# Transformer block: latent attention, mixing branches, gated merge and squared-ReLU feed-forward

A Trainium2 kernel in Tile, and a series of changes to it. Each change is traced through the code, then its result is given.

The kernel splits most fp32 matrix operands into a high and a low float32r part and forms three products per tile with `mm3`; the TensorE instructions keep program order through `InOrder`. Attention, the spatial, conv and pool branches, the gated merge and the output projection come first, and the projection's result is normalised and transposed into `hh_` and `hl_`. The first four `w1` blocks are multiplied directly in the two `early` loops, and the rest in pairs through sums and differences of blocks held in `hsum` and `S4`. Activations go to 32 `u` tiles, from which `second()` accumulates the left half of the output in four `acc` banks and the final loop the right half in `acc2`. Tagged buffers in `wp`, `us` and `mm` rotate, and the scheduler orders reads, writes and slot reuse from the tiles each instruction touches.

## The kernel

This version passes the check below.

~~~python
import math
from contextlib import ExitStack
import numpy as np
import concourse.bass as bass
import concourse.tile as tile
from concourse import mybir
from concourse.masks import make_identity
F32 = mybir.dt.float32
F32R = mybir.dt.float32r
I32 = mybir.dt.int32
AF = mybir.ActivationFunctionType
ALU = mybir.AluOpType
AX = mybir.AxisListType
PSUM = bass.MemoryType.PSUM
P = 128
S = 512
NT = S // P
D = 1024
KD = D // P
H = 4
DN, DR, DV = 64, 32, 64
DQ = DN + DR
QR, KVR = 256, 128
NA = QR + KVR + DR
SGW = 256
DFF = 4096
NFF = DFF // P
EPS = 1e-6
WINDOWS = (2, 4, 8, 16)
WARM = 8
TWO_PI = 2.0 * math.pi
def _pieces(v, bits):
    out = []
    for b in bits:
        if b is None or v == 0.0:
            out.append(float(np.float32(v)))
            v = 0.0
            continue
        m, e = math.frexp(v)
        c = math.ldexp(round(math.ldexp(m, b)), e - b)
        out.append(c)
        v -= c
    return out
def _centred(v):
    return v - TWO_PI * round(v / TWO_PI)
_C0 = dict(gpre=KD, invf=16)
_C1 = dict(gateb=32, qn=2, kvn=1, convw=6, pscale=2, invw=2, invc=32, sgb=256, lng=256, lnb=256, sgw=512)
def _cols(spec):
    at, o = {}, 0
    for k, n in spec.items():
        at[k] = (o, o + n)
        o += n
    return at, o
C0, NC0 = _cols(_C0)
C1, NC1 = _cols(_C1)
LINE = 64
def lines(n):
    return -(-n // LINE) * LINE
def build(ctx, tc, d, out):
    nc = tc.nc
    DVE, POOL = nc.vector, nc.gpsimd
    class InOrder:
        def __init__(self, engine, on):
            self.engine, self.on = engine, on
        def __getattr__(self, name):
            op = getattr(self.engine, name)
            def issue(*a, **k):
                ins = op(*a, **k)
                if self.on:
                    tc.keep_in_program_order(ins)
                return ins
            return issue
    PE, ACT = InOrder(nc.tensor, True), InOrder(nc.scalar, False)
    def f(t):
        return t.bitcast(F32)
    const = ctx.enter_context(tc.tile_pool(name="const", bufs=1))
    wp = ctx.enter_context(tc.tile_pool(name="wp", bufs=1))
    def load(src, n=1024):
        raw = wp.tile([P, 1024], F32, tag="raw", name="raw", bufs=3)
        nc.sync.dma_start(raw[:, :n], src)
        return raw
    def split_w(raw, n=1024):
        hi = wp.tile([P, 1024], F32R, tag="wh", name="wh", bufs=5)
        lo = wp.tile([P, 1024], F32R, tag="wl", name="wl", bufs=5)
        ACT.copy(hi[:, :n], raw[:, :n])
        DVE.tensor_tensor(lo[:, :n], raw[:, :n], f(hi)[:, :n], ALU.subtract)
        return hi, lo
    def weights(src, n=1024):
        return split_w(load(src, n), n)
    def mm3(ps, lhs, rhs, start, stop, more=False):
        k = dict(skip_group_check=more)
        PE.matmul(ps, lhs[0], rhs[0], start=start, stop=False, **k)
        PE.matmul(ps, lhs[0], rhs[1], start=False, stop=False, **k)
        PE.matmul(ps, lhs[1], rhs[0], start=False, stop=stop, **k)
    def sl(pair, *ix):
        return pair[0][ix], pair[1][ix]
    def rsqrt(dst, src, n):
        POOL.tensor_tensor(dst, src, nhalf[:, :n], ALU.pow)
    c0 = const.tile([P, NC0], F32, name="c0")
    pos = const.tile([P, NT], I32, name="pos")
    POOL.dma_start(pos, d["pos"])
    ident = const.tile([P, P], F32, name="ident")
    make_identity(nc, ident)
    ones = const.tile([P, P], F32, name="ones")
    POOL.memset(ones, 1.0)
    nhalf = const.tile([P, 8], F32, name="nhalf")
    POOL.memset(nhalf, -0.5)
    warm = const.tile([P, P], F32, name="warm")
    DVE.memset(warm, 0.0)
    const.tile([P, 16], F32, name="fill")
    act0 = const.tile([P, 1], F32, name="act0")
    ACT.copy(act0, warm[:, :1])
    mask = const.tile([P, P], F32, name="mask")
    POOL.memset(mask, 0.0)
    POOL.affine_select(out=mask, in_=mask, compare_op=ALU.is_ge, fill=-3.0e38, base=0,
                       pattern=[[-1, P]], channel_multiplier=1)
    def k0(n):
        return c0[:, C0[n][0]:C0[n][1]]
    def k1(n):
        return c1[:, C1[n][0]:C1[n][1]]
    s1 = ctx.enter_context(ExitStack())
    zp = s1.enter_context(tc.tile_pool(name="zp", bufs=1))
    outs = s1.enter_context(tc.tile_pool(name="outs", bufs=1))
    gp = s1.enter_context(tc.tile_pool(name="gp", bufs=1))
    mm = ctx.enter_context(tc.tile_pool(name="mm", bufs=8, space=PSUM))
    def bank(name):
        return mm.tile([P, 512], F32, tag="mm", name=name)
    ps = bank("warm")
    for _ in range(WARM):
        PE.matmul(ps[:, :P], warm, warm, start=True, stop=True)
    zh = zp.tile([P, KD, S], F32R, name="zh")
    zl = zp.tile([P, KD, S], F32R, name="zl")
    z = (zh, zl)
    rbc = zp.tile([P, S], F32, name="rbc")
    rx = zp.tile([P, lines(NT)], F32, name="rx")[:, :NT]
    cs = zp.tile([P, 2, NT, 16], F32, name="cs")
    c1 = zp.tile([P, lines(NC1)], F32, name="c1")[:, :NC1]
    def halves(name):
        return [outs.tile([P, 2, S], F32R, name=f"{name}{c}") for c in "hl"]
    aT, bT, cT, dT = halves("a"), halves("b"), halves("c"), halves("d")
    s2 = ExitStack()
    st = s2.enter_context(tc.tile_pool(name="st", bufs=1, reuse_waits="tile"))
    groups = ((0, 1), (1, 2), (2, 4), (4, 6), (6, 8))
    xts, was = [], []
    for a, b in groups:
        xt = st.tile([P, 2, S], F32, tag="xT", name="xT", bufs=4)
        if a == 0:
            nc.sync.dma_start(xt[:, 0, :S // 2], d["xT"][:, 0, :S // 2])
            nc.sync.dma_start(c0, d["c0"])
        else:
            nc.sync.dma_start(xt[:, :b - a, :], d["xT"][:, a:b, :])
        xts.append(xt)
        wa = st.tile([P, 2, NA], F32, tag="wA", name="wA", bufs=3)
        nc.sync.dma_start(wa[:, :b - a, :], d["wA"][:, a:b, :])
        was.append(wa)
        if a == 0:
            nc.sync.dma_start(xt[:, 0, S // 2:], d["xT"][:, 0, S // 2:])
    wv = [load(d["wV"][i]) for i in range(2)]
    wah = st.tile([P, KD, NA], F32R, name="wah")
    wal = st.tile([P, KD, NA], F32R, name="wal")
    cos, sin = cs[:, 0], cs[:, 1]
    def rope_tables():
        n2, n1 = 2.0 ** 22, 2.0 ** 11
        c_a, c_b, c_c = _pieces(TWO_PI, (12, 12, None))
        ph = _pieces(_centred(n2), (11, 11, None))
        th = _pieces(_centred(n1), (11, 11, None))
        def small(name, dt=F32):
            return st.tile([P, NT, 16], dt, name=name)
        posf = st.tile([P, NT], F32, name="posf")
        DVE.tensor_copy(posf, pos)
        ang, ii = small("ang"), small("ii", I32)
        kn, km, kk_, sres, lres = small("kn"), small("km"), small("kk"), small("sres"), small("lres")
        DVE.tensor_tensor(ang, posf.unsqueeze(2).broadcast_to([P, NT, 16]),
                          k0("invf").unsqueeze(1).broadcast_to([P, NT, 16]), ALU.mult)
        def rint(dst, src, scale):
            DVE.tensor_scalar(ii, src, scale, None, ALU.mult)
            DVE.tensor_copy(dst, ii)
        def fma(dst, a, c, b):
            DVE.scalar_tensor_tensor(dst, a, c, b, ALU.mult, ALU.add)
        rint(kn, ang, 1.0 / n2)
        fma(ang, kn, -n2, ang)
        rint(km, ang, 1.0 / n1)
        fma(lres, km, -n1, ang)
        DVE.tensor_scalar(sres, km, th[0], None, ALU.mult)
        fma(sres, kn, ph[0], sres)
        rint(kk_, sres, 1.0 / TWO_PI)
        fma(sres, kk_, -c_a, sres)
        fma(sres, kk_, -c_b, sres)
        fma(sres, km, th[1], sres)
        fma(sres, kn, ph[1], sres)
        fma(sres, kk_, -c_c, sres)
        fma(sres, km, th[2], sres)
        fma(sres, kn, ph[2], sres)
        rint(kk_, lres, 1.0 / TWO_PI)
        fma(lres, kk_, -c_a, lres)
        fma(lres, kk_, -c_b, lres)
        fma(lres, kk_, -c_c, lres)
        DVE.tensor_tensor(sres, sres, lres, ALU.add)
        rint(kk_, sres, 1.0 / TWO_PI)
        fma(sres, kk_, -c_a, sres)
        fma(sres, kk_, -c_b, sres)
        fma(sres, kk_, -c_c, sres)
        top = 3.1415925
        DVE.tensor_scalar(sres, sres, top, -top, ALU.min, ALU.max)
        DVE.scalar_tensor_tensor(lres, sres, -1.0, sres, ALU.mult, ALU.max)
        DVE.tensor_scalar(lres, lres, -1.0, 0.5 * math.pi, ALU.mult, ALU.add)
        return lres, sres
    psA = [bank("psA") for _ in range(NT)]
    for (a, b), xt, wa in zip(groups, xts, was):
        if a == 1:
            angles = rope_tables()
        for k in range(a, b):
            g = k0("gpre")[:, k:k + 1]
            if k == 0:
                DVE.tensor_copy(wah[:, k, :], wa[:, k - a, :])
            for c in (slice(0, S // 2), slice(S // 2, S)) if k == 0 else (slice(0, S),):
                ACT.activation(zh[:, k, c], xt[:, k - a, c], AF.Copy, scale=g)
                ins = DVE.scalar_tensor_tensor(zl[:, k, c], xt[:, k - a, c], g, f(zh)[:, k, c], ALU.mult, ALU.subtract)
                if k == 0:
                    tc.keep_in_program_order(ins)
            if k:
                ACT.copy(wah[:, k, :], wa[:, k - a, :])
            DVE.tensor_tensor(wal[:, k, :], wa[:, k - a, :], f(wah)[:, k, :], ALU.subtract)
            for i, (zz, ww) in enumerate(((zh, wah), (zl, wah), (zh, wal))):
                for t in range(NT):
                    PE.matmul(psA[t][:, :NA], zz[:, k, t * P:(t + 1) * P], ww[:, k, :],
                              start=k == 0 and i == 0, stop=k == KD - 1 and i == 2)
    wv = [split_w(w) for w in wv]
    ssx = st.tile([P, NT], F32, name="ssx")
    for t in range(NT):
        xk = st.tile([P, D], F32, tag="xk", name="xk", bufs=3)
        nc.sync.dma_start(xk, d["x"][t * P:(t + 1) * P, :])
        ACT.activation(xk, xk, AF.Square, accum_out=ssx[:, t:t + 1])
    ACT.on = True
    ACT.activation(cos, angles[0], AF.Sin)
    ACT.activation(sin, angles[1], AF.Sin)
    DVE.tensor_scalar(ssx, ssx, 1.0 / D, EPS, ALU.mult, ALU.add)
    rsqrt(rx, ssx, NT)
    dg = gp.tile([P, S], F32, tag="g", name="dg", bufs=6)
    for t in range(NT):
        DVE.tensor_scalar(dg[:, t * P:(t + 1) * P], ident, rx[:, t:t + 1], None, ALU.mult)
    nc.sync.dma_start(c1, d["c1"])
    s2.close()
    s3 = ExitStack()
    sp = s3.enter_context(tc.tile_pool(name="sp", bufs=1, reuse_waits="tile"))
    bp = s3.enter_context(tc.tile_pool(name="bp", bufs=1, reuse_waits="tile"))
    def split(dst, j, src):
        ACT.copy(dst[0][:, j, :], src)
        DVE.tensor_tensor(dst[1][:, j, :], src, f(dst[0])[:, j, :], ALU.subtract)
    ahead = {}
    def feature_block(name, i):
        w = ahead.pop((name, i), None) or weights(d[name][i])
        ps = bank("fb")
        for k in range(KD):
            mm3(ps, sl(w, slice(None), slice(k * P, (k + 1) * P)), sl(z, slice(None), k, slice(None)), k == 0, k == KD - 1)
        return ps
    def branches():
        gv = bp.tile([P, NT, SGW], F32, name="gv")
        mv = bp.tile([P, NT, 2], F32, name="mv")
        rv = bp.tile([P, NT], F32, name="rv")
        wsg = bp.tile([P, 4, P], F32, name="wsg")
        wpo = bp.tile([P, 2, P], F32, name="wpo")
        for t in range(NT):
            ps = bank("sgv")
            for k in range(KD):
                mm3(ps[:, :SGW], sl(z, slice(None), k, slice(t * P, (t + 1) * P)),
                    sl(wv[k // 4], slice(None), slice((k % 4) * SGW, (k % 4 + 1) * SGW)), k == 0, k == KD - 1)
            ACT.activation(gv[:, t, :], ps[:, :SGW], AF.Gelu_apprx_tanh, scale=rx[:, t:t + 1])
            bs = bp.tile([P, 6], F32, tag="bs", name="bs", bufs=2)
            DVE.bn_stats(bs, gv[:, t, :])
            DVE.bn_aggr(mv[:, t, :], bs)
            yield
        POOL.affine_select(out=wsg, in_=k1("sgw").rearrange("p (g t) -> p g t", g=4), compare_op=ALU.is_ge,
                           fill=0.0, base=0, pattern=[[0, 4], [1, P]], channel_multiplier=-1)
        POOL.memset(wpo, 0.0)
        for g in range(4):
            o = (g % 2) * 64
            nc.sync.dma_start(wpo[o:o + 64, g // 2, o:o + 64], d["wpool"][g])
        def scaled(dst, i):
            DVE.tensor_tensor(dst, feature_block("wF", i), rbc, ALU.mult)
        def tmp(name, n=S):
            return bp.tile([P, 528], F32, tag=name, name=name)[:, :n]
        us_ = []
        for j in range(2):
            u = bp.tile([P, S], F32, tag="po", name="gu", bufs=2)
            scaled(u, j)
            ACT.activation(u, u, AF.Gelu_apprx_tanh)
            us_.append(u)
            yield
            if j:
                continue
            DVE.tensor_scalar(rv, mv[:, :, 1], EPS, None, ALU.add)
            rsqrt(rv, rv, NT)
            for t in range(NT):
                DVE.tensor_scalar(gv[:, t, :], gv[:, t, :], mv[:, t, 0:1], rv[:, t:t + 1], ALU.subtract, ALU.mult)
                DVE.tensor_tensor(gv[:, t, :], gv[:, t, :], k1("lng"), ALU.mult)
                DVE.tensor_tensor(gv[:, t, :], gv[:, t, :], k1("lnb"), ALU.add)
        def spatial():
            for j in range(2):
                ps = bank("sg")
                for n in range(NT):
                    for gg in range(2):
                        g = 2 * j + gg
                        PE.matmul(ps[gg * 64:(gg + 1) * 64, n * P:(n + 1) * P], gv[:, n, g * 64:(g + 1) * 64], wsg[:, g, :],
                                  start=True, stop=True)
                s = tmp("s")
                DVE.tensor_tensor(s.rearrange("p (n t) -> p n t", n=NT), ps.rearrange("p (n t) -> p n t", n=NT),
                                  k1("sgb")[:, j * P:(j + 1) * P].unsqueeze(1).broadcast_to([P, NT, P]), ALU.add)
                DVE.tensor_tensor(s, us_[j], s, ALU.mult)
                split(bT, j, s)
        def mix(j, po):
            ps = bank("pm")
            PE.matmul(ps, wpo[:, j, :], po, start=True, stop=True)
            sc = k1("pscale")[:, j:j + 1]
            ACT.activation(dT[0][:, j, :], ps, AF.Copy, scale=sc)
            DVE.scalar_tensor_tensor(dT[1][:, j, :], ps, sc, f(dT[0])[:, j, :], ALU.mult, ALU.subtract)
        pooled = []
        for j in range(2):
            pp = tmp("zc", S + 16)
            POOL.memset(pp[:, :16], 0.0)
            scaled(pp[:, 16:], 8 + j)
            if j == 0:
                spatial()
            src, sums, w = pp, [], 1
            while w < WINDOWS[2 * j + 1]:
                dst = tmp(("u", "s")[len(sums) % 2], S + 16)
                a = 2 * w - 1
                DVE.tensor_tensor(dst[:, a:], src[:, a:], src[:, a - w:S + 16 - w], ALU.add)
                sums.append(dst)
                src, w = dst, 2 * w
            po = bp.tile([P, S], F32, tag="po", name="po", bufs=2)
            for gg in range(2):
                r = slice(gg * 64, (gg + 1) * 64)
                sw = sums[-2 + gg]
                DVE.scalar_tensor_tensor(po[r], sw[r, 16:], k1("invw")[r, j:j + 1], pp[r, 16:], ALU.mult, ALU.subtract)
                DVE.tensor_tensor(po[r, :16], sw[r, 16:32], k1("invc")[r, j * 16:(j + 1) * 16], ALU.mult)
                DVE.tensor_tensor(po[r, :16], po[r, :16], pp[r, 16:32], ALU.subtract)
            pooled.append(po)
            yield
        cw = k1("convw")
        for j in range(2):
            zc = tmp("zc", S + 2)
            xin, y = tmp("u"), tmp("s")
            POOL.memset(zc[:, :2], 0.0)
            scaled(xin, 2 + 3 * j)
            yield
            scaled(zc[:, 2:], 3 + 3 * j)
            mix(j, pooled[j])
            DVE.tensor_tensor(zc[:, 2:], zc[:, 2:], xin, ALU.mult)
            DVE.tensor_scalar(y, zc[:, 0:S], cw[:, j * 3:j * 3 + 1], None, ALU.mult)
            for k in (1, 2):
                DVE.scalar_tensor_tensor(y, zc[:, k:k + S], cw[:, j * 3 + k:j * 3 + k + 1], y, ALU.mult, ALU.add)
            yield
            bg = tmp("u")
            scaled(bg, 4 + 3 * j)
            DVE.tensor_tensor(y, y, bg, ALU.mult)
            split(cT, j, y)
            yield
    def gate(b, i):
        ps = feature_block("wG", 4 * b + i)
        g = gp.tile([P, S], F32, tag="g", name="g", bufs=6)
        DVE.tensor_tensor(g, ps, rbc, ALU.mult)
        return g
    gates = []
    def merge(b):
        for i, g in enumerate(gates):
            ACT.activation(g, g, AF.Sigmoid, bias=k1("gateb")[:, i * 8 + b:i * 8 + b + 1])
        w = weights(d["wB"][b])
        prev = None
        for i, br in ((1, bT), (2, cT), (3, dT), (0, aT)):
            g = gates[i]
            ps = bank("y")
            for k in range(2):
                mm3(ps, sl(w, slice(None), slice((2 * i + k) * P, (2 * i + k + 1) * P)),
                    sl(br, slice(None), k, slice(None)), k == 0, k == 1)
            DVE.tensor_tensor(g, g, ps, ALU.mult)
            if prev is not None:
                DVE.tensor_tensor(g, g, prev, ALU.add)
            prev = g
        ACT.copy(mh[:, b, :], prev)
        DVE.tensor_tensor(ml[:, b, :], prev, f(mh)[:, b, :], ALU.subtract)
        gates.clear()
    others = branches()
    done = object()
    def other():
        if next(others, done) is done and len(gates) < 4:
            gates.append(gate(0, len(gates)))
    s3a = ExitStack()
    ap_ = s3a.enter_context(tc.tile_pool(name="ap", bufs=1, reuse_waits="tile"))
    cA = ap_.tile([P, NT, NA], F32, name="cA")
    ssc = ap_.tile([P, 2, NT], F32, name="ssc")
    rc = ap_.tile([P, 2, NT], F32, name="rc")
    sq = ap_.tile([P, QR], F32, name="sq")
    for t in range(NT):
        ACT.activation(sq, psA[t][:, :QR], AF.Square, accum_out=ssc[:, 0, t:t + 1])
        ACT.activation(sq[:, :KVR], psA[t][:, QR:QR + KVR], AF.Square, accum_out=ssc[:, 1, t:t + 1])
    ahead["wF", 0] = weights(d["wF"][0])
    wq = weights(d["uq"], 2 * H * DQ)
    wk = weights(d["ukv"], H * (DN + DV))
    DVE.tensor_tensor(rc[:, 0], rx, rx, ALU.mult)
    for j, n in enumerate((QR, KVR)):
        DVE.tensor_tensor(ssc[:, j], ssc[:, j], rc[:, 0], ALU.mult)
        DVE.tensor_scalar(ssc[:, j], ssc[:, j], 1.0 / n, EPS, ALU.mult, ALU.add)
    rsqrt(rc.rearrange("p a t -> p (a t)"), ssc.rearrange("p a t -> p (a t)"), 2 * NT)
    for j in range(2):
        DVE.tensor_tensor(rc[:, j], rc[:, j], rx, ALU.mult)
    for t in range(NT):
        ACT.activation(cA[:, t, :QR], psA[t][:, :QR], AF.Copy, scale=rc[:, 0, t:t + 1])
        DVE.tensor_scalar(cA[:, t, QR:QR + KVR], psA[t][:, QR:QR + KVR], rc[:, 1, t:t + 1], None, ALU.mult)
        DVE.tensor_scalar(cA[:, t, QR + KVR:], psA[t][:, QR + KVR:NA], rx[:, t:t + 1], None, ALU.mult)
    def rope(x1, x2, cos, sin, tmp):
        a, b, c, e = tmp
        DVE.tensor_tensor(a, x1, cos, ALU.mult)
        DVE.tensor_tensor(b, x2, sin, ALU.mult)
        DVE.tensor_tensor(c, x2, cos, ALU.mult)
        DVE.tensor_tensor(e, x1, sin, ALU.mult)
        DVE.tensor_tensor(x1, a, b, ALU.subtract)
        DVE.tensor_tensor(x2, c, e, ALU.add)
    def rtmp():
        return [ap_.tile([P, 4, 16], F32, tag=f"rt{j}", name=f"rt{j}", bufs=2) for j in range(4)]
    rope(cA[:, :, NA - 32:NA - 16], cA[:, :, NA - 16:], cos, sin, rtmp())
    other()
    other()
    psr = bank("psr")
    for t in range(NT):
        PE.matmul(psr[:, t * P:(t + 1) * P], ones, dg[:, t * P:(t + 1) * P], start=True, stop=True)
    DVE.tensor_copy(rbc, psr)
    other()
    other()
    def transposed(dst, src, scale):
        ps = bank("tr")
        for t in range(NT):
            PE.transpose(ps[:, t * P:(t + 1) * P], src(t), ident)
        ACT.activation(dst[0], ps, AF.Copy, scale=scale)
        DVE.scalar_tensor_tensor(dst[1], ps, scale, f(dst[0]), ALU.mult, ALU.subtract)
    cq, ck = cT, sl(dT, slice(None), 0, slice(None))
    for j in range(2):
        transposed(sl(cq, slice(None), j, slice(None)), lambda t: cA[:, t, j * P:(j + 1) * P], k1("qn")[:, j:j + 1])
    transposed(ck, lambda t: cA[:, t, QR:QR + P], k1("kvn"))
    qT = [[sp.tile([DQ, S], F32R, name=f"q{c}{h}") for c in "hl"] for h in range(H)]
    kT = [[sp.tile([DQ, S], F32R, name=f"k{c}{h}") for c in "hl"] for h in range(H)]
    def split_rows(dst, rows, src):
        ACT.copy(dst[0][rows, :], src)
        DVE.tensor_tensor(dst[1][rows, :], src, f(dst[0])[rows, :], ALU.subtract)
    v = sp.tile([P, NT, H * DV], F32, name="v")
    ACT.on = False
    other()
    ps = bank("kr")
    for t in range(NT):
        PE.transpose(ps[:DQ, t * P:(t + 1) * P], cA[:, t, NA - DQ:], ident)
    for h in range(H):
        split_rows(kT[h], slice(DN, DQ), ps[DN:DQ, :])
    q = ap_.tile([P, NT, H * DQ], F32, name="q")
    qr = q[:, :, H * DN:].rearrange("p t (h e) -> p t h e", h=H)
    for t in range(NT):
        ps = bank("q")
        for k in range(2):
            mm3(ps[:, :H * DQ], sl(cq, slice(None), k, slice(t * P, (t + 1) * P)),
                sl(wq, slice(None), slice(k * H * DQ, (k + 1) * H * DQ)), k == 0, k == 1)
        ACT.copy(q[:, t], ps[:, :H * DQ])
        rope(qr[:, t, :, :16], qr[:, t, :, 16:],
             cos[:, t].unsqueeze(1).broadcast_to([P, H, 16]), sin[:, t].unsqueeze(1).broadcast_to([P, H, 16]), rtmp())
    for j in range(2):
        ps = bank("kn")
        mm3(ps, sl(wk, slice(None), slice(j * P, (j + 1) * P)), ck, True, True)
        split_rows(kT[2 * j], slice(0, DN), ps[:DN, :])
        split_rows(kT[2 * j + 1], slice(0, DN), ps[DN:, :])
    for t in range(NT):
        ps = bank("v")
        mm3(ps[:, :H * DV], sl(ck, slice(None), slice(t * P, (t + 1) * P)), sl(wk, slice(None), slice(H * DN, 512)), True, True)
        ACT.copy(v[:, t, :], ps[:, :H * DV])
    other()
    for j in range(3):
        ps = bank("qT")
        for t in range(NT):
            PE.transpose(ps[:, t * P:(t + 1) * P], q[:, t, j * P:(j + 1) * P], ident)
        if j < 2:
            split_rows(qT[2 * j], slice(0, DN), ps[:DN, :])
            split_rows(qT[2 * j + 1], slice(0, DN), ps[DN:, :])
        else:
            for h in range(H):
                split_rows(qT[h], slice(DN, DQ), ps[h * DR:(h + 1) * DR, :])
    other()
    s3a.close()
    scale = DQ ** -0.5
    s3c = ExitStack()
    tp = s3c.enter_context(tc.tile_pool(name="tp", bufs=1, reuse_waits="tile"))
    po, sums, held = {}, {}, {}
    def scores(t, h):
        n = (t + 1) * P
        if h == 0:
            sums[t] = tp.tile([P, H], F32, tag="sums", name="sums", bufs=2)
        ps = bank("s")
        wide = max(n, 2 * P)
        mm3(ps[:, :wide], sl(qT[h], slice(None), slice(t * P, n)), sl(kT[h], slice(None), slice(0, wide)), True, True)
        DVE.tensor_tensor(ps[:, t * P:n], ps[:, t * P:n], mask, ALU.add)
        m = tp.tile([P, 2], F32, tag="m", name="m", bufs=3)
        DVE.reduce_max(m[:, 0:1], ps[:, :n], axis=AX.X)
        DVE.tensor_scalar(m[:, 1:2], m[:, 0:1], -scale, None, ALU.mult)
        p = tp.tile([P, S], F32, tag="p", name="p", bufs=3)
        ACT.activation(p[:, :n], ps[:, :n], AF.Exp, bias=m[:, 1:2], scale=scale, accum_out=sums[t][:, h:h + 1])
        held[t, h] = p
    def turn(t, h):
        p, n = held.pop((t, h)), (t + 1) * P
        ps = bank("pT")
        for j in range(t + 1):
            PE.transpose(ps[:, j * P:(j + 1) * P], p[:, j * P:(j + 1) * P], ident)
        pT = tp.tile([P, S], F32, tag="pT", name="pT", bufs=3)
        ACT.copy(pT[:, :n], ps[:, :n])
        held[t, h] = pT
    def values(t, h):
        pT = held.pop((t, h))
        if h == 0:
            po[t] = bank("po")
        for j in range(t + 1):
            PE.matmul(po[t][:, h * DV:(h + 1) * DV], pT[:, j * P:(j + 1) * P], v[:, j, h * DV:(h + 1) * DV],
                      start=j == 0, stop=j == t)
        if h == H - 1:
            r = tp.tile([P, H], F32, tag="rs", name="rs", bufs=2)
            DVE.reciprocal(r, sums[t])
            o = tp.tile([P, H, DV], F32, tag="o", name="o", bufs=2)
            DVE.tensor_tensor(o, po[t][:, :H * DV].rearrange("p (h e) -> p h e", h=H),
                              r.unsqueeze(2).broadcast_to([P, H, DV]), ALU.mult)
            held[t] = o
    def heads(t):
        o = held.pop(t).rearrange("p h e -> p (h e)")
        ps = bank("oT")
        for j in range(2):
            PE.transpose(ps[:, j * P:(j + 1) * P], o[:, j * P:(j + 1) * P], ident)
        src = ps[:, :2 * P].rearrange("p (j q) -> p j q", j=2)
        dst = sl(aT, slice(None), slice(None), slice(t * P, (t + 1) * P))
        ACT.copy(dst[0], src)
        DVE.tensor_tensor(dst[1], src, f(aT[0])[:, :, t * P:(t + 1) * P], ALU.subtract)
    steps = [(t, h) for t in reversed(range(NT)) for h in range(H)]
    for i in range(len(steps) + 6):
        if i < len(steps):
            scores(*steps[i])
        if i % 2 == 0:
            other()
        if 0 <= i - 2 < len(steps):
            turn(*steps[i - 2])
        if 0 <= i - 4 < len(steps):
            values(*steps[i - 4])
        if 0 <= i - 6 < len(steps) and steps[i - 6][1] == H - 1:
            heads(steps[i - 6][0])
    for _ in others:
        pass
    s3c.close()
    s3.close()
    right = dict(side="right")
    TOP = 20
    xp = ctx.enter_context(tc.tile_pool(name="xp", bufs=1, reuse_waits="tile", **right))
    x1 = xp.tile([P, NT, D], F32, name="x1")
    r2 = xp.tile([P, TOP], F32, name="r2")[:, :NT]
    mp = ctx.enter_context(ExitStack())
    mpool = mp.enter_context(tc.tile_pool(name="mp", bufs=1, reuse_waits="tile", **right))
    mh = mpool.tile([P, KD, S], F32R, name="mh")
    ml = mpool.tile([P, KD, S], F32R, name="ml")
    mT = (mh, ml)
    gmix = mpool.tile([P, D], F32, name="gmix")
    gffn = mpool.tile([P, D], F32, name="gffn")
    for b in range(KD):
        while len(gates) < 4:
            gates.append(gate(b, len(gates)))
        merge(b)
    nc.sync.dma_start(gmix, d["gmix"].partition_broadcast(P))
    nc.sync.dma_start(gffn, d["gffn"].partition_broadcast(P))
    for t in range(NT):
        nc.sync.dma_start(x1[:, t, :], d["x"][t * P:(t + 1) * P, :])
    s1.close()
    HK, HS = KD // 2, S // 2
    hs = ExitStack()
    hp_ = hs.enter_context(tc.tile_pool(name="hp", bufs=1, reuse_waits="tile"))
    hp_.tile([P, 8], F32, name="shift")
    hh_ = hp_.tile([P, KD, S], F32R, name="hh")
    hl_ = hp_.tile([P, KD, S], F32R, name="hl")
    h2 = (hh_, hl_)
    hsum = [hp_.tile([P, 3, HK, HS], F32R, name=f"hs{c}") for c in "hl"]
    ws = ExitStack()
    wk_ = ws.enter_context(tc.tile_pool(name="wk", bufs=1, reuse_waits="tile"))
    yg = wk_.tile([P, NT, D], F32, name="yg")
    stt = wk_.tile([P, NT, 4], F32, name="stt")
    def norm_scale(dst, tmp, a, b):
        DVE.tensor_scalar(tmp, b, a, 1.0 / D, ALU.add, ALU.mult)
        rsqrt(dst, tmp, 1)
    def ff1(j, w, ps, lo, hi):
        for k in range(KD):
            mm3(ps[:, lo:hi], sl(w, slice(None), slice(k * P, (k + 1) * P)), sl(h2, slice(None), k, slice(lo, hi)),
                k == 0, k == KD - 1)
    def turn_h(t):
        pts = []
        for j in range(2):
            pt = bank("tr2").rearrange("p (k q) -> p k q", k=4)
            for k in range(4):
                PE.transpose(pt[:, k, :], yg[:, t, (4 * j + k) * P:(4 * j + k + 1) * P], ident)
            dst = sl(h2, slice(None), slice(4 * j, 4 * j + 4), slice(t * P, (t + 1) * P))
            ACT.copy(dst[0], pt)
            DVE.tensor_tensor(dst[1], pt, f(hh_)[:, 4 * j:4 * j + 4, t * P:(t + 1) * P], ALU.subtract)
            pts.append(pt)
        if t >= NT // 2:
            r = slice((t - NT // 2) * P, (t - NT // 2 + 1) * P)
            v = wk_.tile([P, 3, HK, P], F32, tag="sv", name="sv", bufs=2)
            v1, v2, v3 = (v[:, c] for c in range(3))
            DVE.tensor_tensor(v3, f(hh_)[:, :HK, r], pts[0], ALU.subtract)
            DVE.tensor_tensor(v3, v3, f(hl_)[:, :HK, r], ALU.add)
            DVE.tensor_copy(v1, pts[0])
            DVE.tensor_tensor(v1, v1, pts[1], ALU.add)
            DVE.tensor_tensor(v2, pts[1], v3, ALU.subtract)
            for c in (slice(0, 1), slice(1, 3)):
                ACT.copy(hsum[0][:, c, :, r], v[:, c])
                DVE.tensor_tensor(hsum[1][:, c, :, r], v[:, c], f(hsum[0])[:, c, :, r], ALU.subtract)
        sq = wk_.tile([P, D], F32, tag="sq", name="sq", bufs=2)
        ACT.activation(sq, x1[:, t, :], AF.Square, accum_out=stt[:, t, 3:4])
        DVE.tensor_scalar(stt[:, t, 3:4], stt[:, t, 3:4], 1.0 / D, EPS, ALU.mult, ALU.add)
        DVE.reciprocal(r2[:, t:t + 1], stt[:, t, 3:4])
    for hf in range(2):
        wo = [weights(d["wO"][hf, c]) for c in range(4)]
        for t in range(NT):
            ps = bank("wo")
            for k in range(KD):
                mm3(ps, sl(mT, slice(None), k, slice(t * P, (t + 1) * P)),
                    sl(wo[k // 2], slice(None), slice((k % 2) * 512, (k % 2 + 1) * 512)), k == 0, k == KD - 1)
            cols = slice(hf * 512, (hf + 1) * 512)
            sq = wk_.tile([P, D], F32, tag="sq", name="sq", bufs=2)
            ACT.activation(sq[:, :512], ps, AF.Square, accum_out=stt[:, t, hf:hf + 1])
            DVE.tensor_tensor(yg[:, t, cols], ps, gmix[:, cols], ALU.mult)
            if hf == 0:
                DVE.tensor_scalar(stt[:, t, 0:1], stt[:, t, 0:1], D * EPS, None, ALU.add)
                continue
            if t:
                turn_h(t - 1)
            norm_scale(stt[:, t, 2:3], stt[:, t, 3:4], stt[:, t, 0:1], stt[:, t, 1:2])
            for c in (slice(0, 512), slice(512, D)):
                DVE.scalar_tensor_tensor(x1[:, t, c], yg[:, t, c], stt[:, t, 2:3], x1[:, t, c], ALU.mult, ALU.add)
                DVE.tensor_tensor(yg[:, t, c], x1[:, t, c], gffn[:, c], ALU.mult)
    EARLY = 4
    early = []
    for j in range(EARLY):
        if j == EARLY - 1:
            turn_h(NT - 1)
        w, ps = weights(d["w1"][j]), bank("z")
        ff1(j, w, ps, 0, HS)
        early.append((j, w, ps))
    ws.close()
    mp.close()
    up = ctx.enter_context(tc.tile_pool(name="up", bufs=1, reuse_waits="tile", **right))
    u = [up.tile([P, S], F32, name=f"u{j}") for j in range(NFF)]
    sst = up.tile([P, 64], F32, name="sst")[:, :4 * NT].rearrange("p (t c) -> p t c", c=4)
    us = ctx.enter_context(tc.tile_pool(name="us", bufs=3, reuse_waits="tile", **right))
    acc = [bank("acc") for _ in range(NT)]
    pend = []
    def usplit(j):
        uh = us.tile([P, S], F32R, tag="uh", name="uh")
        ul = us.tile([P, S], F32R, tag="ul", name="ul")
        ACT.copy(uh, u[j])
        DVE.tensor_tensor(ul, u[j], f(uh), ALU.subtract)
        return uh, ul
    def ff2(dst, j, w, us_, t, first=0, last=NFF - 1):
        mm3(dst[t], sl(us_, slice(None), slice(t * P, (t + 1) * P)), sl(w, slice(None), slice((j % 2) * 512, (j % 2 + 1) * 512)),
            j == first, j == last)
    w2 = {}
    def second():
        j, us_ = pend.pop(0)
        if j % 2 == 0:
            w2[0] = weights(d["w2"][0, j // 2])
        for t in range(NT):
            ff2(acc, j, w2[0], us_, t)
    def finish(j):
        ACT.activation(u[j], u[j], AF.Relu)
        ACT.activation(u[j], u[j], AF.Square)
        pend.append((j, usplit(j)))
    s4 = [x.rearrange("p (k t) -> p k t", k=2) for x in u[-2:]]
    for k, x in zip((0, 2), s4):
        a, b = slice(HK + k, HK + k + 2), slice(k, k + 2)
        DVE.tensor_tensor(x, f(hh_)[:, a, :HS], f(hsum[0])[:, 1, b], ALU.subtract)
        DVE.tensor_tensor(x, x, f(hl_)[:, a, :HS], ALU.add)
        DVE.tensor_tensor(x, x, f(hsum[1])[:, 1, b], ALU.subtract)
    for j, w, ps in early:
        ff1(j, w, ps, HS, S)
        ACT.activation(u[j], ps, AF.Relu)
        ACT.activation(u[j], u[j], AF.Square)
        pend.append((j, usplit(j)))
        if j:
            second()
    for k, x in zip((0, 2), s4):
        q = sl(h2, slice(None), slice(k, k + 2), slice(HS, S))
        ACT.copy(q[0], x)
        DVE.tensor_tensor(q[1], x, f(q[0]), ALU.subtract)
    A11, A12, A22, S4 = (sl(h2, slice(None), k, t) for k, t in
                         ((slice(0, HK), slice(0, HS)), (slice(HK, KD), slice(0, HS)), (slice(HK, KD), slice(HS, S)),
                          (slice(0, HK), slice(HS, S))))
    S1, S2, S3 = (sl(hsum, slice(None), c) for c in range(3))
    fx = hs.enter_context(tc.tile_pool(name="fx", bufs=1, reuse_waits="tile"))
    B1, B2 = slice(0, 512), slice(512, 1024)
    def small():
        return fx.tile([P, HS], F32, tag="x", name="x", bufs=5)
    def part(ps, w, at, a, first):
        for k in range(HK):
            mm3(ps[:, :HS], sl(w, slice(None), slice(at + k * P, at + (k + 1) * P)), sl(a, slice(None), k),
                first and k == 0, k == HK - 1, not first)
    for j in range(EARLY, NFF, 2):
        g, h = u[j], u[j + 1]
        left, rght = load(d["w1"][j]), load(d["w1"][j + 1])
        w = split_w(left)
        w22 = split_w(rght[:, B2], 512)
        DVE.tensor_tensor(left[:, B1], rght[:, B1], left[:, B1], ALU.subtract)
        DVE.tensor_tensor(rght[:, B1], rght[:, B2], rght[:, B1], ALU.subtract)
        DVE.tensor_tensor(rght[:, B2], rght[:, B2], left[:, B1], ALU.subtract)
        DVE.tensor_tensor(left[:, B2], left[:, B2], rght[:, B2], ALU.subtract)
        wl = split_w(left)
        wr = split_w(rght)
        pa, pb = bank("pa"), bank("pb")
        part(pa, w, 0, A11, True)
        x1_ = small()
        ACT.copy(x1_, pa[:, :HS])
        part(pb, w, 512, A12, True)
        DVE.tensor_tensor(g[:, :HS], pb[:, :HS], x1_, ALU.add)
        pc = bank("pc")
        part(pc, wl, 0, S1, True)
        x5 = small()
        ACT.copy(x5, pc[:, :HS])
        part(pa, wr, 512, S2, False)
        x2 = small()
        ACT.copy(x2, pa[:, :HS])
        pd = bank("pd")
        part(pd, wl, 512, A22, True)
        second()
        part(pc, w22, 0, S4, False)
        DVE.tensor_tensor(h[:, :HS], pc[:, :HS], x2, ALU.add)
        part(pa, wr, 0, S3, False)
        x3 = small()
        ACT.copy(x3, pa[:, :HS])
        DVE.tensor_tensor(g[:, HS:], pd[:, :HS], x3, ALU.add)
        DVE.tensor_tensor(h[:, HS:], x3, x5, ALU.add)
        while len(pend) > 0:
            second()
        finish(j)
        finish(j + 1)
    while pend:
        second()
    hs.close()
    lp = ctx.enter_context(tc.tile_pool(name="lp", bufs=1, reuse_waits="tile"))
    gpost = lp.tile([P, D], F32, name="gpost")
    nc.sync.dma_start(gpost, d["gpost"].partition_broadcast(P))
    fo = lp.tile([P, NT, 512], F32, name="fo")
    for t in range(NT):
        sq = lp.tile([P, S], F32, tag="r", name="r", bufs=2)
        ACT.activation(sq, acc[t], AF.Square, scale=r2[:, t:t + 1], accum_out=sst[:, t, 0:1])
        DVE.tensor_scalar(sst[:, t, 0:1], sst[:, t, 0:1], D * EPS, None, ALU.add)
        DVE.scalar_tensor_tensor(fo[:, t, :], acc[t], r2[:, t:t + 1], gpost[:, :512], ALU.mult, ALU.mult)
    acc2 = [bank("acc2") for _ in range(NT)]
    LAST = 6
    held = []
    for j in range(NFF):
        if j % 2 == 0:
            w = weights(d["w2"][1, j // 2])
        us_ = usplit(j) if j < NFF - LAST else None
        if us_ is None:
            uh = lp.tile([P, S], F32R, name=f"luh{j}")
            ul = lp.tile([P, S], F32R, name=f"lul{j}")
            ACT.copy(uh, u[j])
            DVE.tensor_tensor(ul, u[j], f(uh), ALU.subtract)
            held.append((j, w, (uh, ul)))
        else:
            for t in range(NT):
                ff2(acc2, j, w, us_, t)
    for t in range(NT):
        for j, w, us_ in held:
            ff2(acc2, j, w, us_, t)
        sq = lp.tile([P, S], F32, tag="r", name="r", bufs=2)
        f2 = lp.tile([P, D], F32, tag="f2", name="f2", bufs=2)
        ACT.activation(sq, acc2[t], AF.Square, scale=r2[:, t:t + 1], accum_out=sst[:, t, 1:2])
        norm_scale(sst[:, t, 2:3], sst[:, t, 3:4], sst[:, t, 0:1], sst[:, t, 1:2])
        DVE.scalar_tensor_tensor(f2[:, 512:], acc2[t], r2[:, t:t + 1], gpost[:, 512:], ALU.mult, ALU.mult)
        DVE.scalar_tensor_tensor(f2[:, :512], fo[:, t, :], sst[:, t, 2:3], x1[:, t, :512], ALU.mult, ALU.add)
        nc.sync.dma_start(out[t * P:(t + 1) * P, :512], f2[:, :512])
        DVE.scalar_tensor_tensor(f2[:, 512:], f2[:, 512:], sst[:, t, 2:3], x1[:, t, 512:], ALU.mult, ALU.add)
        nc.sync.dma_start(out[t * P:(t + 1) * P, 512:], f2[:, 512:])
def layout(i):
    a = {k: np.asarray(v)[0] for k, v in i.items()}
    x = a["x"]
    wi = a["w_in"]
    o = np.cumsum([0, QR, KVR, DR, SGW, SGW, 256, 256, 256, 256])
    c = lambda v: np.ascontiguousarray(v)
    def kp(w):
        return w.reshape(-1, P, w.shape[1]).transpose(1, 0, 2)
    def blocks(w):
        k, n = w.shape
        return w.reshape(k // P, P, n // P, P).transpose(2, 1, 0, 3).reshape(n // P, P, -1)
    def pairs(w):
        k = w.shape[0]
        return c(w.reshape(k // 256, 2, P, 2, 512).transpose(3, 0, 2, 1, 4).reshape(2, k // 256, P, 1024))
    col = lambda v: v.reshape(-1, P).T
    every = lambda v: np.broadcast_to(v.reshape(1, -1), (P, v.size))
    g = {}
    g["xT"] = c(kp(x.T))
    g["x"] = c(x)
    g["pos"] = c(a["positions"].reshape(NT, P).T)
    g["wA"] = c(kp(wi[:, :NA]))
    g["wV"] = c(kp(wi[:, o[4]:o[5]]).reshape(P, 2, 1024).transpose(1, 0, 2))
    wx, wb, wc = (blocks(wi[:, o[n]:o[n + 1]]) for n in (5, 6, 7))
    g["wF"] = c(np.stack([*blocks(wi[:, o[3]:o[4]]), wx[0], wc[0], wb[0], wx[1], wc[1], wb[1], *blocks(wi[:, o[8]:o[9]])]))
    gb = blocks(wi[:, o[9]:]).reshape(4, 8, P, 1024).transpose(1, 0, 2, 3)
    g["wG"] = c(gb.reshape(32, P, 1024))
    br = np.concatenate([a["w_br_mla"], a["w_br_sg"], a["w_br_conv"], a["w_br_pool"]], 0)
    g["wB"] = c(blocks(br))
    uq = a["w_uq"].reshape(QR, H, DQ)
    g["uq"] = c(kp(np.concatenate([uq[:, :, :DN].reshape(QR, -1), uq[:, :, DN:].reshape(QR, -1)], 1)).reshape(P, -1))
    ukv = a["w_ukv"].reshape(KVR, H, DN + DV)
    g["ukv"] = c(np.concatenate([ukv[:, :, :DN].reshape(KVR, -1), ukv[:, :, DN:].reshape(KVR, -1)], 1))
    g["wpool"] = c(a["pool_w"])
    g["wO"] = pairs(a["w_out"])
    g["w1"] = c(blocks(a["w_ff1"]))
    g["w2"] = pairs(a["w_ff2"])
    for n, k in (("gmix", "norm_mix_post"), ("gffn", "norm_ffn_pre"), ("gpost", "norm_ffn_post")):
        g[n] = c(a[k])
    invf = (np.float32(10000.0) ** (-np.arange(0, DR, 2, dtype=np.float32) / np.float32(DR))).astype(np.float32)
    win = np.repeat(np.array(WINDOWS, np.float32), 64)
    cnt = np.minimum(np.arange(1, 17, dtype=np.float32)[None, :], win[:, None])
    g["c0"] = c(np.concatenate([col(a["norm_mix_pre"]), every(invf)], 1).astype(np.float32))
    parts = dict(
        gateb=col(a["gate_b"]), qn=col(a["q_norm"]), kvn=col(a["kv_norm"]),
        convw=a["conv_w"].reshape(3, 2, P).transpose(2, 1, 0).reshape(P, 6),
        pscale=col(a["pool_scale"]), invw=col(np.float32(1) / win),
        invc=(np.float32(1) / cnt).reshape(2, P, 16).transpose(1, 0, 2).reshape(P, 32),
        sgb=np.repeat(a["sg_b"].reshape(2, 2, 1, P), 64, axis=2).reshape(2, P, P).transpose(1, 0, 2).reshape(P, 256),
        lng=every(a["sg_ln_g"]), lnb=every(a["sg_ln_b"]),
        sgw=a["sg_w"].transpose(2, 0, 1).reshape(P, 512),
    )
    g["c1"] = c(np.concatenate([parts[k] for k in _C1], 1))
    return g
def kernel(**inputs):
    import concourse.bacc as bacc
    from concourse.bass_utils import run_bass_kernel_spmd
    arrays = layout(inputs)
    nc = bacc.Bacc("TRN2", target_bir_lowering=False, num_devices=1)
    d = {k: nc.dram_tensor(f"in_{k}", v.shape, mybir.dt.from_np(v.dtype), kind="ExternalInput").ap()
         for k, v in arrays.items()}
    out = nc.dram_tensor("out", (S, D), F32, kind="ExternalOutput").ap()
    with tile.TileContext(nc) as tc, ExitStack() as ctx:
        build(ctx, tc, d, out)
    r = run_bass_kernel_spmd(nc, [{f"in_{k}": v for k, v in arrays.items()}], core_ids=[0])
    return np.asarray(r.results[0]["out"]).reshape(1, S, D)
~~~

## The check

Each version is built for the chip and then run in the instruction-level simulator with its race detector on. The run must end, and the outputs must be finite and agree with the reference within bounds. A version can fail by a data race (a PSUM bank conflict among them), a semaphore race, a deadlock, NaN or inf, wrong values, a read of memory that it has not written, or a refusal by the build. The simulator fills memory that was never written with NaN and refuses most reads of bytes that still belong to an earlier tile. Tile gives a tile its slot at its first write; tiles of one tag take their slots in the order in which the code first writes them, while other ready work may be reordered; a deadlock over slots is found when the kernel is built.

## Change 1, to the kernel above

~~~diff
--- before.py
+++ after.py
@@ -580,6 +580,8 @@
     wk_ = ws.enter_context(tc.tile_pool(name="wk", bufs=1, reuse_waits="tile"))
     yg = wk_.tile([P, NT, D], F32, name="yg")
     stt = wk_.tile([P, NT, 4], F32, name="stt")
+    lower = wk_.tile([P, KD, HS], F32, name="lower")
+    v1, v2, v3 = [wk_.tile([P, HK, HS], F32, name=f"v{c}") for c in range(1, 4)]
     def norm_scale(dst, tmp, a, b):
         DVE.tensor_scalar(tmp, b, a, 1.0 / D, ALU.add, ALU.mult)
         rsqrt(dst, tmp, 1)
@@ -598,18 +600,9 @@
             DVE.tensor_tensor(dst[1], pt, f(hh_)[:, 4 * j:4 * j + 4, t * P:(t + 1) * P], ALU.subtract)
             pts.append(pt)
         if t >= NT // 2:
-            r = slice((t - NT // 2) * P, (t - NT // 2 + 1) * P)
-            v = wk_.tile([P, 3, HK, P], F32, tag="sv", name="sv", bufs=2)
-            v1, v2, v3 = (v[:, c] for c in range(3))
-            DVE.tensor_tensor(v3, f(hh_)[:, :HK, r], pts[0], ALU.subtract)
-            DVE.tensor_tensor(v3, v3, f(hl_)[:, :HK, r], ALU.add)
-            DVE.tensor_copy(v1, pts[0])
-            DVE.tensor_tensor(v1, v1, pts[1], ALU.add)
-            DVE.tensor_tensor(v2, pts[1], v3, ALU.subtract)
-            for c in (slice(0, 1), slice(1, 3)):
-                ACT.copy(hsum[0][:, c, :, r], v[:, c])
-                DVE.tensor_tensor(hsum[1][:, c, :, r], v[:, c], f(hsum[0])[:, c, :, r], ALU.subtract)
-        sq = wk_.tile([P, D], F32, tag="sq", name="sq", bufs=2)
+            for j, pt in enumerate(pts):
+                ACT.copy(lower[:, 4 * j:4 * j + 4, (t - NT // 2) * P:(t - NT // 2 + 1) * P], pt)
+        sq = wk_.tile([P, D], F32, tag="sq", name="sq", bufs=1)
         ACT.activation(sq, x1[:, t, :], AF.Square, accum_out=stt[:, t, 3:4])
         DVE.tensor_scalar(stt[:, t, 3:4], stt[:, t, 3:4], 1.0 / D, EPS, ALU.mult, ALU.add)
         DVE.reciprocal(r2[:, t:t + 1], stt[:, t, 3:4])
@@ -621,7 +614,7 @@
                 mm3(ps, sl(mT, slice(None), k, slice(t * P, (t + 1) * P)),
                     sl(wo[k // 2], slice(None), slice((k % 2) * 512, (k % 2 + 1) * 512)), k == 0, k == KD - 1)
             cols = slice(hf * 512, (hf + 1) * 512)
-            sq = wk_.tile([P, D], F32, tag="sq", name="sq", bufs=2)
+            sq = wk_.tile([P, D], F32, tag="sq", name="sq", bufs=1)
             ACT.activation(sq[:, :512], ps, AF.Square, accum_out=stt[:, t, hf:hf + 1])
             DVE.tensor_tensor(yg[:, t, cols], ps, gmix[:, cols], ALU.mult)
             if hf == 0:
@@ -641,10 +634,20 @@
         w, ps = weights(d["w1"][j]), bank("z")
         ff1(j, w, ps, 0, HS)
         early.append((j, w, ps))
+    def halve(c, v):
+        ACT.copy(hsum[0][:, c], v)
+        DVE.tensor_tensor(hsum[1][:, c], v, f(hsum[0])[:, c], ALU.subtract)
+    DVE.tensor_tensor(v1, lower[:, :HK], lower[:, HK:], ALU.add)
+    halve(0, v1)
+    DVE.tensor_tensor(v3, f(hh_)[:, :HK, :HS], lower[:, :HK], ALU.subtract)
+    DVE.tensor_tensor(v3, v3, f(hl_)[:, :HK, :HS], ALU.add)
+    DVE.tensor_tensor(v2, lower[:, HK:], v3, ALU.subtract)
+    halve(1, v2)
+    halve(2, v3)
     ws.close()
     mp.close()
     up = ctx.enter_context(tc.tile_pool(name="up", bufs=1, reuse_waits="tile", **right))
-    u = [up.tile([P, S], F32, name=f"u{j}") for j in range(NFF)]
+    u = [up.tile([P, S], F32, name=f"u{j}") for j in reversed(range(NFF))][::-1]
     sst = up.tile([P, 64], F32, name="sst")[:, :4 * NT].rearrange("p (t c) -> p t c", c=4)
     us = ctx.enter_context(tc.tile_pool(name="us", bufs=3, reuse_waits="tile", **right))
     acc = [bank("acc") for _ in range(NT)]
~~~

The change gathers the lower token half in `lower`, computes `v1`, `v2` and `v3` once after the `early` loop, gives `sq` one buffer and allocates `u` in reverse. Two things are to be checked: whether the enlarged `wk` pool fits in SBUF beside `hp`, `mp` and `xp`, and whether `hsum` receives the same three sums, complete before `s4` and the main loop read them.

`yg` takes 16 KiB per partition, `stt` 64 bytes, `lower` 8 KiB, the three `v` tiles 4 KiB each and the single `sq` 4 KiB, 40.06 KiB in all. Beside it stand `const` with 2.25, `wp` with 13 buffers of 4 KiB, `hp` with 56.03, `xp` with 16.09 and `mp` with 40. The sum is 206.44 KiB, and the Trainium skill (SBUF — State Buffer) gives about 208 KiB usable. Both `sq` lines say `bufs=1`, and each `sq` has one writer and no reader, so one slot serves.

`turn_h(2)` and `turn_h(3)` fill `lower`, the latter at `j == EARLY - 1`, ahead of its readers. `v1` adds its two halves, `v3` is `hh_` minus the first half plus `hl_`, and `v2` is the second half minus `v3`: the same formulas as the removed lines. `halve` stores `v1`, `v2` and `v3` at 0, 1 and 2. The reads by `s4` and `part` come later in the code and wait for these writes; a `u` tile on `wk` bytes waits for accesses of `wk` tiles, which all stand above `ws.close()` and need no `u` tile.

Verdict: it passes the check.

Result: the version passed the check.

## Change 2, on top of change 1

~~~diff
--- before.py
+++ after.py
@@ -84,6 +84,14 @@
         lo = wp.tile([P, 1024], F32R, tag="wl", name="wl", bufs=5)
         ACT.copy(hi[:, :n], raw[:, :n])
         DVE.tensor_tensor(lo[:, :n], raw[:, :n], f(hi)[:, :n], ALU.subtract)
+        return hi, lo
+    def split_by_dma(src):
+        raw = load(src)
+        hi = wp.tile([P, 1024], F32R, tag="wh", name="wh", bufs=5)
+        lo = wp.tile([P, 1024], F32R, tag="wl", name="wl", bufs=5)
+        ACT.copy(hi, raw)
+        ACT.activation(lo, f(hi), AF.Copy, scale=-1.0)
+        POOL.dma_start(lo, src.bitcast(F32R), accum_op=ALU.add)
         return hi, lo
     def weights(src, n=1024):
         return split_w(load(src, n), n)
@@ -631,7 +639,7 @@
     for j in range(EARLY):
         if j == EARLY - 1:
             turn_h(NT - 1)
-        w, ps = weights(d["w1"][j]), bank("z")
+        w, ps = split_by_dma(d["w1"][j]), bank("z")
         ff1(j, w, ps, 0, HS)
         early.append((j, w, ps))
     def halve(c, v):
@@ -647,7 +655,7 @@
     ws.close()
     mp.close()
     up = ctx.enter_context(tc.tile_pool(name="up", bufs=1, reuse_waits="tile", **right))
-    u = [up.tile([P, S], F32, name=f"u{j}") for j in reversed(range(NFF))][::-1]
+    u = [up.tile([P, S], F32, name=f"u{j}") for j in range(NFF)]
     sst = up.tile([P, 64], F32, name="sst")[:, :4 * NT].rearrange("p (t c) -> p t c", c=4)
     us = ctx.enter_context(tc.tile_pool(name="us", bufs=3, reuse_waits="tile", **right))
     acc = [bank("acc") for _ in range(NT)]
@@ -682,9 +690,9 @@
         ff1(j, w, ps, HS, S)
         ACT.activation(u[j], ps, AF.Relu)
         ACT.activation(u[j], u[j], AF.Square)
+        if j == EARLY - 1:
+            second()
         pend.append((j, usplit(j)))
-        if j:
-            second()
     for k, x in zip((0, 2), s4):
         q = sl(h2, slice(None), slice(k, k + 2), slice(HS, S))
         ACT.copy(q[0], x)
@@ -718,6 +726,8 @@
         ACT.copy(x1_, pa[:, :HS])
         part(pb, w, 512, A12, True)
         DVE.tensor_tensor(g[:, :HS], pb[:, :HS], x1_, ALU.add)
+        if j == EARLY:
+            second()
         pc = bank("pc")
         part(pc, wl, 0, S1, True)
         x5 = small()
@@ -735,10 +745,16 @@
         ACT.copy(x3, pa[:, :HS])
         DVE.tensor_tensor(g[:, HS:], pd[:, :HS], x3, ALU.add)
         DVE.tensor_tensor(h[:, HS:], x3, x5, ALU.add)
-        while len(pend) > 0:
+        while pend:
             second()
+        if j == NFF - 2:
+            ahead_u = usplit(0)
         finish(j)
         finish(j + 1)
+    acc2 = [bank("acc2") for _ in range(NT)]
+    w = weights(d["w2"][1, 0])
+    for t in range(NT):
+        ff2(acc2, 0, w, ahead_u, t)
     while pend:
         second()
     hs.close()
@@ -751,10 +767,9 @@
         ACT.activation(sq, acc[t], AF.Square, scale=r2[:, t:t + 1], accum_out=sst[:, t, 0:1])
         DVE.tensor_scalar(sst[:, t, 0:1], sst[:, t, 0:1], D * EPS, None, ALU.add)
         DVE.scalar_tensor_tensor(fo[:, t, :], acc[t], r2[:, t:t + 1], gpost[:, :512], ALU.mult, ALU.mult)
-    acc2 = [bank("acc2") for _ in range(NT)]
     LAST = 6
     held = []
-    for j in range(NFF):
+    for j in range(1, NFF):
         if j % 2 == 0:
             w = weights(d["w2"][1, j // 2])
         us_ = usplit(j) if j < NFF - LAST else None
~~~

The change forms the early `w1` low parts by an accumulating DMA, restores the order of `u`, delays early `second()` calls and starts `acc2` before `acc` is finished. Two things are to be checked: whether `lo` holds source minus `hi` before `ff1` reads it, and whether the `us` and `wh`/`wl` buffers suffice for every tile live under the new order of `second()`, `usplit` and `weights`.

`ACT.copy(hi, raw)` fills `hi`, and `ACT.activation(lo, f(hi), AF.Copy, scale=-1.0)` leaves minus `hi` in `lo`. The `POOL.dma_start` with `accum_op=ALU.add` then adds the source; the Trainium skill (DMA: Bandwidth & Descriptors) allows accumulation on the GpSimd queue only. Each step touches a tile of the step before, and `ff1` reads `lo`, so each waits: `lo` is source minus `hi`.

`usplit` of 0, 1 and 2 fills the three `us` slots; at `j == 3` `second()` finishes index 0 before `usplit(3)`. In the first main iteration `w2[0]`, `w`, `w22`, `wl` and `wr` make five of five `wh`. The added `second()` finishes index 1 and frees that pair before index 2 loads the next. At `j == NFF - 2`, `while pend:` empties the list, so `ahead_u` and the two tiles of `finish` make three. Four `acc` and four `acc2` banks are the eight of `mm` once `pa` to `pd` are read. The loop from 1 still finds in `w` the pair for index 1.

Verdict: it passes the check.

Result: the version passed the check.

## Change 3, on top of change 2

~~~diff
--- before.py
+++ after.py
@@ -655,7 +655,7 @@
     ws.close()
     mp.close()
     up = ctx.enter_context(tc.tile_pool(name="up", bufs=1, reuse_waits="tile", **right))
-    u = [up.tile([P, S], F32, name=f"u{j}") for j in range(NFF)]
+    u = [up.tile([P, S], F32, name=f"u{j}") for j in reversed(range(NFF))][::-1]
     sst = up.tile([P, 64], F32, name="sst")[:, :4 * NT].rearrange("p (t c) -> p t c", c=4)
     us = ctx.enter_context(tc.tile_pool(name="us", bufs=3, reuse_waits="tile", **right))
     acc = [bank("acc") for _ in range(NT)]
~~~

The change allocates the `u` tiles in reverse order while keeping their indices. Two things are to be checked: whether the `u` tiles written in the `early` loop can take bytes of the closed `wk` pool once `lower`, `v1`, `v2` and `v3` have been read, and whether the two `s4` tiles, now placed first in `up`, keep their values until they are copied into `h2`.

The `early` loop writes `u[0]` to `u[3]`. `up` holds 32 tiles of 2 KiB and 256 bytes in either order, so only places move. `lower` is last read by `DVE.tensor_tensor(v2, lower[:, HK:], v3, ALU.subtract)`, and `v1`, `v2` and `v3` by their `halve` calls, all before `ws.close()`. Those reads need `turn_h`, `hh_` and `hl_`, and no `u` tile. A `u` tile on `wk` bytes therefore waits for work that does not wait for it. Over `mp` the last readers are the products with `mT`, `gmix` and `gffn`, which stand earlier still.

`s4` views `u[-2:]`, which after `[::-1]` are still indices 30 and 31. Every `u` tile has its own name and so its own slot, and the writes of `u[0]` to `u[3]` go elsewhere. `ACT.copy(q[0], x)` and the subtraction below it read both tiles after the `early` loop. Their next writers are `g` and `h` at `j == 30`, the last of fourteen main iterations, and those writes wait for the reads.

Verdict: it passes the check.

Result: the version passed the check.

## Change 4, on top of change 2

~~~diff
--- before.py
+++ after.py
@@ -655,7 +655,7 @@
     ws.close()
     mp.close()
     up = ctx.enter_context(tc.tile_pool(name="up", bufs=1, reuse_waits="tile", **right))
-    u = [up.tile([P, S], F32, name=f"u{j}") for j in range(NFF)]
+    u = [up.tile([P, S], F32, name=f"u{j}") for j in reversed(range(NFF))][::-1]
     sst = up.tile([P, 64], F32, name="sst")[:, :4 * NT].rearrange("p (t c) -> p t c", c=4)
     us = ctx.enter_context(tc.tile_pool(name="us", bufs=3, reuse_waits="tile", **right))
     acc = [bank("acc") for _ in range(NT)]
@@ -726,8 +726,6 @@
         ACT.copy(x1_, pa[:, :HS])
         part(pb, w, 512, A12, True)
         DVE.tensor_tensor(g[:, :HS], pb[:, :HS], x1_, ALU.add)
-        if j == EARLY:
-            second()
         pc = bank("pc")
         part(pc, wl, 0, S1, True)
         x5 = small()
~~~

The change allocates `u` in reverse and removes the extra `second()` in the first iteration of the main loop. Two things are to be checked: whether `w2[0]` and the four splits of that iteration fit the five `wh`/`wl` buffers with the pair held longer, and whether the remaining `second()` calls empty `pend` before `finish` needs new `us` buffers.

After the `early` loop `w2[0]` is the pair for indices 0 and 1, and `pend` holds 1, 2 and 3. The first main iteration splits `w`, `w22`, `wl` and `wr`, which take the four slots that the early weights leave after `ff1(j, w, ps, HS, S)`. With `w2[0]` that is five of five in `wh` and in `wl`. The parts up to `part(pd, wl, 512, A22, True)` need no pair beyond those four. The `second()` after it finishes index 1 with the held pair and loads nothing. By then `w`, `wl` and that pair have had their last use, so the pair for index 2, loaded in `while pend:`, gets a slot.

The three `us` slots hold 1, 2 and 3. That `second()` frees one and `while pend:` two, all ahead of `finish(4)` and `finish(5)`. Later iterations begin with two entries and empty them the same way, and at `j == 30` `ahead_u` and two new tiles make three. Reversing `u` moves places only: the reads of `wk` and `mp` precede their closing and need no `u` tile.

Verdict: it passes the check.

Result: the version passed the check.

## Change 5, on top of change 1

~~~diff
--- before.py
+++ after.py
@@ -602,7 +602,7 @@
         if t >= NT // 2:
             for j, pt in enumerate(pts):
                 ACT.copy(lower[:, 4 * j:4 * j + 4, (t - NT // 2) * P:(t - NT // 2 + 1) * P], pt)
-        sq = wk_.tile([P, D], F32, tag="sq", name="sq", bufs=1)
+        sq = wk_.tile([P, D], F32, tag="sq", name="sq", bufs=2)
         ACT.activation(sq, x1[:, t, :], AF.Square, accum_out=stt[:, t, 3:4])
         DVE.tensor_scalar(stt[:, t, 3:4], stt[:, t, 3:4], 1.0 / D, EPS, ALU.mult, ALU.add)
         DVE.reciprocal(r2[:, t:t + 1], stt[:, t, 3:4])
@@ -614,7 +614,7 @@
                 mm3(ps, sl(mT, slice(None), k, slice(t * P, (t + 1) * P)),
                     sl(wo[k // 2], slice(None), slice((k % 2) * 512, (k % 2 + 1) * 512)), k == 0, k == KD - 1)
             cols = slice(hf * 512, (hf + 1) * 512)
-            sq = wk_.tile([P, D], F32, tag="sq", name="sq", bufs=1)
+            sq = wk_.tile([P, D], F32, tag="sq", name="sq", bufs=2)
             ACT.activation(sq[:, :512], ps, AF.Square, accum_out=stt[:, t, hf:hf + 1])
             DVE.tensor_tensor(yg[:, t, cols], ps, gmix[:, cols], ALU.mult)
             if hf == 0:
@@ -644,6 +644,8 @@
     DVE.tensor_tensor(v2, lower[:, HK:], v3, ALU.subtract)
     halve(1, v2)
     halve(2, v3)
+    DVE.tensor_tensor(v1, f(hh_)[:, HK:, :HS], v2, ALU.subtract)
+    DVE.tensor_tensor(v1, v1, f(hl_)[:, HK:, :HS], ALU.add)
     ws.close()
     mp.close()
     up = ctx.enter_context(tc.tile_pool(name="up", bufs=1, reuse_waits="tile", **right))
@@ -672,12 +674,6 @@
         ACT.activation(u[j], u[j], AF.Relu)
         ACT.activation(u[j], u[j], AF.Square)
         pend.append((j, usplit(j)))
-    s4 = [x.rearrange("p (k t) -> p k t", k=2) for x in u[-2:]]
-    for k, x in zip((0, 2), s4):
-        a, b = slice(HK + k, HK + k + 2), slice(k, k + 2)
-        DVE.tensor_tensor(x, f(hh_)[:, a, :HS], f(hsum[0])[:, 1, b], ALU.subtract)
-        DVE.tensor_tensor(x, x, f(hl_)[:, a, :HS], ALU.add)
-        DVE.tensor_tensor(x, x, f(hsum[1])[:, 1, b], ALU.subtract)
     for j, w, ps in early:
         ff1(j, w, ps, HS, S)
         ACT.activation(u[j], ps, AF.Relu)
@@ -685,10 +681,9 @@
         pend.append((j, usplit(j)))
         if j:
             second()
-    for k, x in zip((0, 2), s4):
-        q = sl(h2, slice(None), slice(k, k + 2), slice(HS, S))
-        ACT.copy(q[0], x)
-        DVE.tensor_tensor(q[1], x, f(q[0]), ALU.subtract)
+    A21 = sl(h2, slice(None), slice(0, HK), slice(HS, S))
+    ACT.copy(A21[0], v1)
+    DVE.tensor_tensor(A21[1], v1, f(A21[0]), ALU.subtract)
     A11, A12, A22, S4 = (sl(h2, slice(None), k, t) for k, t in
                          ((slice(0, HK), slice(0, HS)), (slice(HK, KD), slice(0, HS)), (slice(HK, KD), slice(HS, S)),
                           (slice(0, HK), slice(HS, S))))
@@ -735,10 +730,16 @@
         ACT.copy(x3, pa[:, :HS])
         DVE.tensor_tensor(g[:, HS:], pd[:, :HS], x3, ALU.add)
         DVE.tensor_tensor(h[:, HS:], x3, x5, ALU.add)
-        while len(pend) > 0:
+        while pend:
             second()
+        if j == NFF - 2:
+            ahead_u = usplit(0)
         finish(j)
         finish(j + 1)
+    acc2 = [bank("acc2") for _ in range(NT)]
+    w = weights(d["w2"][1, 0])
+    for t in range(NT):
+        ff2(acc2, 0, w, ahead_u, t)
     while pend:
         second()
     hs.close()
@@ -751,10 +752,9 @@
         ACT.activation(sq, acc[t], AF.Square, scale=r2[:, t:t + 1], accum_out=sst[:, t, 0:1])
         DVE.tensor_scalar(sst[:, t, 0:1], sst[:, t, 0:1], D * EPS, None, ALU.add)
         DVE.scalar_tensor_tensor(fo[:, t, :], acc[t], r2[:, t:t + 1], gpost[:, :512], ALU.mult, ALU.mult)
-    acc2 = [bank("acc2") for _ in range(NT)]
     LAST = 6
     held = []
-    for j in range(NFF):
+    for j in range(1, NFF):
         if j % 2 == 0:
             w = weights(d["w2"][1, j // 2])
         us_ = usplit(j) if j < NFF - LAST else None
~~~

The change gives `sq` two buffers, computes the fourth sum in `v1` instead of `s4`, copies it to `A21` after the `early` loop, and starts `acc2` earlier. Two things are to be checked: whether `wk` with the larger `sq` fits in SBUF beside `hp`, `mp` and `xp`, and whether `v1` still owns its bytes when `A21` is copied after `ws.close()`.

`wk` holds `yg` with 16 KiB per partition, `stt` with 64 bytes, `lower` with 8 KiB, `v1` to `v3` with 12 KiB and `sq`, 4 KiB a buffer and now two: 44.06 KiB. Open beside it are `const` with 2.25, `wp` with 3 + 5 + 5 buffers of 4 KiB, `hp` with 56.03, `xp` with 16.09 and `mp` with 40, since `mp.close()` follows `ws.close()`. Those are 166.38 KiB, and the sum is 210.44. The Trainium skill (SBUF — State Buffer) counts 224 KiB active less 16 KiB of descriptor scratch, about 208. `wk` is over by more than 2 KiB.

The second place is no fault here. The size is met first, because a pool needs a place before any of its tiles gets a slot. The build ends at the size of `wk`.

Verdict: the build refuses it.

Result: the version was refused by the build.

~~~text
ValueError: Not enough space for pool "wk" with 44.0625 kb per partition, max_allocated=0 in MemoryType.SB. There was 41.46875 kb per partition left
  Pool allocated at kernel.py:580
  line 843, in kernel: with tile.TileContext(nc) as tc, ExitStack() as ctx:
~~~

## Change 6, on top of change 1

~~~diff
--- before.py
+++ after.py
@@ -644,6 +644,8 @@
     DVE.tensor_tensor(v2, lower[:, HK:], v3, ALU.subtract)
     halve(1, v2)
     halve(2, v3)
+    DVE.tensor_tensor(v1, f(hh_)[:, HK:, :HS], v2, ALU.subtract)
+    DVE.tensor_tensor(v1, v1, f(hl_)[:, HK:, :HS], ALU.add)
     ws.close()
     mp.close()
     up = ctx.enter_context(tc.tile_pool(name="up", bufs=1, reuse_waits="tile", **right))
@@ -735,10 +737,16 @@
         ACT.copy(x3, pa[:, :HS])
         DVE.tensor_tensor(g[:, HS:], pd[:, :HS], x3, ALU.add)
         DVE.tensor_tensor(h[:, HS:], x3, x5, ALU.add)
-        while len(pend) > 0:
+        while pend:
             second()
+        if j == NFF - 2:
+            ahead_u = usplit(0)
         finish(j)
         finish(j + 1)
+    acc2 = [bank("acc2") for _ in range(NT)]
+    w = weights(d["w2"][1, 0])
+    for t in range(NT):
+        ff2(acc2, 0, w, ahead_u, t)
     while pend:
         second()
     hs.close()
@@ -751,10 +759,9 @@
         ACT.activation(sq, acc[t], AF.Square, scale=r2[:, t:t + 1], accum_out=sst[:, t, 0:1])
         DVE.tensor_scalar(sst[:, t, 0:1], sst[:, t, 0:1], D * EPS, None, ALU.add)
         DVE.scalar_tensor_tensor(fo[:, t, :], acc[t], r2[:, t:t + 1], gpost[:, :512], ALU.mult, ALU.mult)
-    acc2 = [bank("acc2") for _ in range(NT)]
     LAST = 6
     held = []
-    for j in range(NFF):
+    for j in range(1, NFF):
         if j % 2 == 0:
             w = weights(d["w2"][1, j // 2])
         us_ = usplit(j) if j < NFF - LAST else None
~~~

The change writes a further result into `v1` before `ws.close()` and moves the first `acc2` product ahead of the last `second()` calls. Two things are to be checked: whether `v1` is rewritten only after `halve(0, v1)` has read it, and whether `ahead_u` and the `acc2` banks find free slots while `acc` and `pend` are live.

`halve(0, v1)` reads `v1` twice, in `ACT.copy(hsum[0][:, c], v)` and in the subtraction after it. The first new line writes the same tile below them, and the scheduler holds a write behind earlier reads, so `hsum` index 0 keeps the old sum. `v2` is complete by then, and the new line only reads it. Both new lines stand before `ws.close()` and need `hh_`, `hl_` and `v2`, so the release of `v1` waits for nothing in the second `early` loop. `s4` is still formed from `hh_`, `hl_` and `hsum`.

At `j == NFF - 2` the `second()` after `pd` and `while pend:` finish indices 28 and 29 before `ahead_u = usplit(0)`. With the tiles of `finish(30)` and `finish(31)` that is three of three `us` slots. `pa` to `pd` are read into `g`, `h` and the `x` tiles, so their four banks pass to `acc2` beside the four of `acc`, eight in all. Index 0 starts each `acc2` group once; `range(1, NFF)` continues without a second start, and index 1 uses the other half of the `w` already loaded.

Verdict: it passes the check.

Result: the version passed the check.
